# Transformer layer with cached windowed attention and top-two mixture of experts

A Trainium2 kernel in raw Bass, and a series of changes to it. Each change is traced through the code, then its result is given.

The kernel projects nine 128-row tiles into queries, keys and values, runs two sets of eight-head attention with cached keys, and adds the output to the residual rows. A router then picks two of 32 experts per row, and the vector and tensor engines build slot tables for blocks of 128 rows. A loop of 12 trips with four blocks each, guarded by `b < nb`, loads expert weights from the sync engine, gathers rows and scatter-adds results on gpsimd, and runs the matmuls through PSUM with scalar and vector copies. The SBUF buffers are hand-placed columns of `arena`, many of which later stages reuse, and PSUM is one tensor cut into eight banks. Only explicit semaphore counts order the engines and DMAs, some of them started with extra counts by `sem_inc`.

## The inputs

The reference program's inputs, by name, type and shape:

~~~text
x_prompt: float32 [1, 1024, 1024]
x_sample: float32 [1, 32, 1024]
cache_a_k: float32 [1, 1, 128, 2, 64]
cache_a_v: float32 [1, 1, 128, 2, 64]
cache_b_k: float32 [1, 1, 256, 8, 64]
cache_b_v: float32 [1, 1, 256, 8, 64]
norm1: float32 [1, 1024]
w_in: float32 [1, 1024, 2304]
q_norm_a: float32 [1, 64]
k_norm_a: float32 [1, 64]
q_norm_b: float32 [1, 64]
k_norm_b: float32 [1, 64]
sinks_a: float32 [1, 8]
rel_bias_b: float32 [1, 8, 257]
out_norm_a: float32 [1, 512]
out_norm_b: float32 [1, 512]
w_out: float32 [1, 1024, 1024]
norm2: float32 [1, 1024]
w_router_group: float32 [1, 1024, 4]
b_router_group: float32 [1, 4]
w_router_expert: float32 [1, 4, 1024, 8]
b_router_expert: float32 [1, 4, 8]
w_gate: float32 [1, 4, 8, 1024, 256]
w_up: float32 [1, 4, 8, 1024, 256]
w_down: float32 [1, 4, 8, 256, 1024]
~~~

## The kernel

This version passes the check below. Parts that the changes do not touch are left out, as marked.

~~~python
import numpy as np
import concourse.bass as bass
from concourse import mybir
from contextlib import ExitStack
F32 = mybir.dt.float32
BF16 = mybir.dt.bfloat16
I32 = mybir.dt.int32
ALU = mybir.AluOpType
ACT = mybir.ActivationFunctionType
AXX = mybir.AxisListType.X
D = 1024
P = 128
KD = D // P
SEQ, DEC = 1024, 32
NT = SEQ // P + 1
ROWS = NT * P
HD = 64
HEADS = 8
CACHE_A, CACHE_B = 128, 256
EPS = 1e-6
NG, NE, FF = 4, 32, 256
NR = NG + NE
NBLOCK = 48
NINFO = NBLOCK + 2
KW = 5 * P
EW = 2 * KD * FF + 2 * D
FAR = 1 << 20
BIG = 1e30
CHUNK = (512, 256, 512, 512, 512)
Z_BANK = (0, 1, 2, 3, 1)
CHUNK_AT = (0, 4096, 6144, 10240, 14336)
class Chain:
    def __init__(self, eng, sem):
        self.eng, self.sem, self.base, self.k, self.i, self.per = eng, sem, 0, 0, None, 0
    def enter(self, i, per):
        self.i, self.per, self.k, self.base = i, per, 0, self.base + self.k
    def leave(self, times):
        assert self.k == self.per, (self.k, self.per)
        self.base, self.k, self.i = self.base + times * self.per, 0, None
    def link(self, ins):
        ins.then_inc(self.sem, 1)
        self.k += 1
        v = self.base + self.k
        v = v if self.i is None else self.i * self.per + v
        self.eng.wait_ge(self.sem, v)
def tile_keys(t):
    if t == NT - 1:
        return ([(ROWS, CACHE_A), (SEQ, DEC)], [(ROWS, CACHE_B), (SEQ, DEC)])
    a, b = max(0, t - 1), max(0, t - 4)
    return ([(a * P, (t + 1 - a) * P)], [(b * P, (t + 1 - b) * P)])
def build(nc, d, o):
    ctx = ExitStack()
    with ctx:
        def sem(name):
            return ctx.enter_context(nc.semaphore(name))
        arena = ctx.enter_context(nc.sbuf_tensor("arena", [P, 52700], F32))
        ps = ctx.enter_context(nc.psum_tensor("ps", [P, 8 * 512], F32))
        top = [0]
        def place(n, at=None):
            a = top[0] if at is None else at
            if at is None:
                top[0] += n
            assert a + n <= 52700, (a, n)
            return arena[:, a:a + n]
# ... lines 65 to 76 left out
        psum_e = place(2 * 16).rearrange("p (b c) -> p b c", b=2)
        esink = place(HEADS)
        rden = place(16)
        sso, rso = place(2), place(2)
        ss2, rs2 = place(1), place(1)
        ctl = place(64).bitcast(I32)
        slot_token = place(NINFO).bitcast(I32)
        slot_weight = place(NINFO)
        gidx = place(4).bitcast(I32)
        qt = place(NT * D).rearrange("p (t g c) -> p t g c", t=NT, g=8)
        row = qt.rearrange("p t g c -> p t (g c)")
        free_from = top[0]
        KC = ROWS + CACHE_B
        ktb = place(4 * KC).rearrange("p (g c) -> p g c", g=4)
        KCA = ROWS + CACHE_A
        kta = place(KCA)
        vb = place((NT + 2) * 512).rearrange("p (t c) -> p t c", t=NT + 2)
        va = place((NT + 1) * P).rearrange("p (t c) -> p t c", t=NT + 1)
        region = top[0]
        w_in = place(KD * sum(CHUNK))
        xt = place(2 * D).rearrange("p (b k c) -> p b k c", b=2, k=KD)
        xr = place(2 * D).rearrange("p (b c) -> p b c", b=2)
        z = place(2 * 1664).rearrange("p (b c) -> p b c", b=2)
        sq = place(1664)
        top[0] = region
        bm = place(HEADS * KW).rearrange("p (h c) -> p h c", h=HEADS)
        maskb = place(KW)
# ... lines 104 to 126 left out
        def rt(n):
            return place(NT * n).rearrange("p (t c) -> p t c", t=NT)
# ... lines 129 to 133 left out
        cmp9 = place(NE * 9).rearrange("p (a b) -> p a b", b=9)
        nblk, excl, incl, basev = place(NE), place(NE), place(NE), place(NE)
        prod = place(NE * NE).rearrange("p (a b) -> p a b", a=NE)
        cmpb = place(NINFO * NE).rearrange("p (a b) -> p a b", b=NE)
        ctlf = place(64)
        slots = place(NT * 2).rearrange("p (t k) -> p t k", k=2)
        sloti = place(NT * 2).bitcast(I32).rearrange("p (t k) -> p t k", k=2)
        slotr = place(NT * 2).bitcast(I32).rearrange("p (t k) -> p t k", k=2)
        slotb = place(NT * 2).bitcast(I32).rearrange("p (t k) -> p t k", k=2)
        slotrf = place(NT * 2).rearrange("p (t k) -> p t k", k=2)
        slotbf = place(NT * 2).rearrange("p (t k) -> p t k", k=2)
        in_row = place(4 * P).rearrange("p (b c) -> p b c", b=4)
        in_block = place(4 * 2 * NINFO).rearrange("p (b a c) -> p b a c", b=4, a=2)
        rtop = top[0]
        assert rtop <= region
        dtop = [free_from]
        def dplace(n):
            dtop[0] += n
            return place(n, dtop[0] - n)
        wx = [dplace(EW) for _ in range(4)][::-1]
        assert rtop <= free_from + 2 * EW
        xg = dplace(4 * D).rearrange("p (b c) -> p b c", b=4)
        xgt = dplace(2 * D).rearrange("p (b k c) -> p b k c", b=2, k=KD)
        yb = dplace(2 * D).rearrange("p (b c) -> p b c", b=2)
        sil = dplace(FF).rearrange("p (b c) -> p b c", b=2)
        hd = dplace(FF).rearrange("p (b c) -> p b c", b=2)
        hdt = dplace(FF).rearrange("p (b c) -> p b c", b=2)
        def bank(n, a=0, b=512):
            return ps[:, n * 512 + a:n * 512 + b]
        o_ps = bank(5)
        def scores_at(u, width):
            return 0 if u % 2 == 0 else (1024 if width <= 512 else 1024 + 512 - KW)
        h2d = nc.dram_tensor("h2_rows", [ROWS, D], F32).ap()
        s_const = sem("constants_loaded")
        s_win = [sem(f"w_in{c}_loaded") for c in range(5)]
        s_xt = [sem(f"xt{j}_loaded") for j in range(2)]
        s_xr = [sem(f"xrow{j}_loaded") for j in range(2)]
        s_cache = sem("caches_loaded")
        s_maska = sem("mask_a_loaded")
        s_bload = sem("bias_and_mask_b_loaded")
        s_cload = sem("stage_c_weights_loaded")
        s_xc = [sem(f"residual{j}_loaded") for j in range(2)]
        s_rload = sem("routing_constants_loaded")
        s_xg = sem("xt_scaled")
# ... lines 178 to 216 left out
        s_v12 = sem("top2_difference")
        s_v12e = sem("top2_exp")
        s_mb = sem("membership_ready")
        s_cum = sem("positions_counted")
        s_ctl = sem("block_experts_ready")
        s_in = sem("slot_masks_made")
        s_inv = sem("slot_masks_used")
        s_slot = sem("slot_tables_ready")
        s_x2o = sem("residual_stored")
        s_w = [sem(f"expert_loaded{j}") for j in range(4)]
        s_g = [sem(f"rows_gathered{j}") for j in range(4)]
        s_gi = sem("indices_copied")
        s_xgz = sem("gather_buffers_cleared")
        s_bx = sem("rows_transposed")
        s_xa = sem("rows_t_copied_by_act")
        s_xv = sem("rows_t_copied_by_dve")
        s_gu = sem("gate_up_made")
        s_sil = sem("silu_ready")
        s_h = sem("hidden_ready")
        s_ht = sem("hidden_transposed")
        s_hta = sem("hidden_t_copied")
        s_y = sem("expert_out_made")
        s_ya = sem("expert_out_copied_by_act")
        s_yv = sem("expert_out_copied_by_dve")
        s_add = sem("expert_out_added")
        s_kv = sem("states_stored")
        s_dve = sem("dve_own")
        s_act = sem("act_own")
        s_pool = sem("pool_own")
        C_TR, C_H = 5, 3
        units = [(t, m, h) for t in range(NT) for m in (0, 1) for h in range(HEADS)]
        NU = len(units)
        def unit_info(u):
            t, m, h = units[u]
            segs = tile_keys(t)[m]
            tiles, c = [], 0
            for col, n in segs:
                for k in range(0, n, P):
                    tiles.append((c + k, (col + k) // P, min(P, n - k)))
                c += n
            return t, m, h, segs, tiles, c
        def first_bias(t, m):
            if t == NT - 1:
                return 0 if m == 0 else 2 * P
            return ((1 - min(t, 1)) if m == 0 else (4 - min(t, 4))) * P
        def pieces(do, u):
            for t in (u // 16 - 2, u // 16 - 1):
                if 0 <= t < NT:
                    do(t, u - 16 * (t + 1))
        block = ctx.enter_context(nc.Block())
        @block.sync
        def _(sp_):
            def load_x(t, j):
                sp_.dma_start(xt[:, j], d["xT"][t]).then_inc(s_xt[j], 16)
                sp_.dma_start(xr[:, j], d["x"][t]).then_inc(s_xr[j], 16)
# ... lines 272 to 300 left out
            def store_rows(t):
                sp_.wait_ge(s_x2, 2 * (t + 1))
                sp_.dma_start(o["y"][t * P:(t + 1) * P, :], row[:, t]).then_inc(s_x2o, 16)
                sp_.wait_ge(s_h2, t + 1)
                sp_.dma_start(h2d[t * P:(t + 1) * P, :], h2[:, t % 2]).then_inc(s_h2o[t % 2], 16)
# ... lines 306 to 316 left out
            for dst, name in ((c_valid, "valid"), (c_far, "far"), (c_token, "token"), (tri, "tri"), (ones, "ones")):
                sp_.dma_start(dst, d[name]).then_inc(s_rload, 16)
            sp_.dma_start(c_row, d["row"].partition_broadcast(P)).then_inc(s_rload, 16)
            sp_.wait_ge(s_ctl, 1)
            nb = sp_.value_load(ctl[0:1, NINFO:NINFO + 1], min_val=17, max_val=NBLOCK)
            with sp_.Fori(0, NBLOCK // 4) as i:
                for j in range(4):
                    with sp_.If(i * 4 + j < nb):
                        e = sp_.value_load(ctl[0:1, bass.ds(i * 4 + j, 1)], min_val=0, max_val=NE - 1)
                        if j == 2:
                            sp_.wait_ge(s_slot, 1)
                        sp_.wait_ge(s_y, i * 4 + j + 1)
                        sp_.dma_start(wx[j], d["wexp"][bass.ds(e, 1)].rearrange("a p c -> p (a c)")).then_inc(s_w[j], 16)
        @block.gpsimd
        def _(pool):
            nc.gpsimd.memset(eps, EPS).then_inc(s_eps, 1)
            pool.wait_ge(s_const, 16 * 6)
            gain = g1.unsqueeze(2).broadcast_to([P, KD, P])
            def scale_x(wait, j):
                pool.wait_ge(s_xt[j], wait)
                nc.gpsimd.tensor_tensor(xt[:, j], xt[:, j], gain, ALU.mult).then_inc(s_xg, 1)
            scale_x(16, 0)
            with pool.Fori(0, 4) as i:
                scale_x(i * 16 + 16, 1)
                scale_x(i * 16 + 32, 0)
            pool.wait_ge(s_pv, NU)
            pool.wait_ge(s_rv, NT)
            pool.wait_ge(s_h2o[0], 16 * 5)
            pool.wait_ge(s_h2o[1], 16 * 4)
            nc.gpsimd.memset(xg, 0.0).then_inc(s_xgz, 1)
            pool.wait_ge(s_slot, 1)
            nb = pool.value_load(ctl[0:1, NINFO:NINFO + 1], min_val=17, max_val=NBLOCK)
            pool.wait_ge(s_xgz, 1)
            pool.dma_start(yb[:, 0], d["x"][0]).then_inc(s_add, 16)
            pool.wait_ge(s_add, 16)
            pool.wait_ge(s_x2o, 16 * NT)
            chain = Chain(pool, s_pool)
            row_bound = pool.to_reg(ROWS - 1)
            def gather(b, j):
                chain.link(nc.gpsimd.tensor_copy(gidx[:, j:j + 1], slot_token[:, bass.ds(b, 1)]))
                pool.sem_inc(s_gi, 1)
                pool.indirect_dma_start(
                    out=xg[:, j], out_offset=None, in_=h2d,
                    in_offset=bass.IndirectOffsetOnAxis(ap=gidx[:, j:j + 1], axis=0),
                    bounds_check=row_bound, oob_is_err=False).then_inc(s_g[j], 16)
            gather(0, 0)
            gather(1, 1)
            with pool.Fori(0, NBLOCK // 4) as i:
                chain.enter(i, 4)
                for j in range(4):
                    b = i * 4 + j
                    with pool.If(b < nb):
                        pool.wait_ge(s_bx, b + 1)
                        pool.wait_ge(s_add, i * 64 + (16 * j + 16))
                        gather(b + 2, (j + 2) % 4)
                        pool.wait_ge(s_ya, b + 2)
                        pool.wait_ge(s_yv, b + 2)
                        pool.sem_inc(s_gi, 1)
                        pool.indirect_dma_start(
                            out=o["y"], out_offset=bass.IndirectOffsetOnAxis(ap=gidx[:, j:j + 1], axis=0),
                            in_=yb[:, j % 2], in_offset=None, bounds_check=row_bound,
                            oob_is_err=False, compute_op=ALU.add).then_inc(s_add, 16)
            added = pool.value_load(ctl[0:1, NINFO + 1:NINFO + 2], min_val=16, max_val=16 * (NBLOCK + 1))
            pool.wait_ge(s_add, added)
            pool.wait_ge(s_kv, 16 * 8)
        @block.scalar
        def _(act):
            for c in range(5):
                act.dma_start(w_in[:, CHUNK_AT[c]:CHUNK_AT[c] + KD * CHUNK[c]],
                              d["w_in"][:, CHUNK_AT[c]:CHUNK_AT[c] + KD * CHUNK[c]]).then_inc(s_win[c], 16)
                if c == 0:
                    act.dma_start(g1, d["g1"]).then_inc(s_const, 16)
                    act.dma_start(ident, d["ident"]).then_inc(s_const, 16)
                    act.dma_start(g64, d["g64"].partition_broadcast(P)).then_inc(s_const, 16)
                    act.dma_start(rope, d["rope"]).then_inc(s_const, 16)
                    act.dma_start(sinks, d["sinks"].partition_broadcast(P)).then_inc(s_const, 16)
                    act.dma_start(rbias, d["rbias"].partition_broadcast(P)).then_inc(s_const, 16)
            act.dma_start(ktb[:, :, ROWS:], d["ckb"]).then_inc(s_cache, 16)
            act.dma_start(kta[:, ROWS:], d["cka"]).then_inc(s_cache, 16)
            act.dma_start(vb[:, NT:, :], d["cvb"]).then_inc(s_cache, 16)
            act.dma_start(va[:, NT, :], d["cva"]).then_inc(s_cache, 16)
            chain = Chain(act, s_act)
            nc.scalar.preload_act_table_set("natural_log_exp_and_others")
            act.wait_ge(s_eps, 1)
            def rstd(out, ms):
                chain.link(nc.scalar.activation(out, ms, ACT.Ln, bias=eps))
                return nc.scalar.activation(out, out, ACT.Exp, scale=-0.5)
            act.sem_inc(s_zev, 5)
            act.sem_inc(s_tea, 2)
            act.sem_inc(s_ssx, 1)
            def square_x(wait, sq1, j):
                act.wait_ge(s_xr[j], wait)
                nc.scalar.activation(xr[:, j], xr[:, j], ACT.Square, scale=D ** -0.5,
                                     accum_out=ssx[:, j:j + 1]).then_inc(s_ssx, 5)
                act.wait_ge(s_ssx, sq1)
                rstd(rsx[:, j:j + 1], ssx[:, j:j + 1]).then_inc(s_rsx, 1)
            def chunks_out(t5, t4, t1, tt, j):
                act.wait_ge(s_rsx, t1)
                act.wait_ge(s_tr, t4)
                vbt = vb[:, tt, :] if isinstance(tt, int) else vb[:, bass.ds(tt, 1), :].rearrange("p a c -> p (a c)")
                vat = va[:, tt, :] if isinstance(tt, int) else va[:, bass.ds(tt, 1), :].rearrange("p a c -> p (a c)")
                for c, dst in enumerate((z[:, j, 0:512], None, z[:, j, 640:1152], z[:, j, 1152:1664], vbt)):
# ... lines 419 to 425 left out
            def heads_rstd(t1):
                act.wait_ge(s_ss26, t1)
                rstd(rs26, ss26).then_inc(s_rs26, 1)
            def transposes_out(t4, tt, col):
                act.wait_ge(s_tr, t4 + C_TR + 1)
                q = qt[:, tt, 0:4, :] if isinstance(tt, int) else qt[:, bass.ds(tt, 1), 0:4, :].rearrange("p a g c -> p (a g) c")
                nc.scalar.activation(q, bank(5).rearrange("p (g c) -> p g c", g=4), ACT.Copy,
                                     scale=HD ** -0.5).then_inc(s_tea, 1)
                act.wait_ge(s_tr, t4 + C_TR + 2)
                nc.scalar.activation(ktb[:, :, bass.ds(col, P)], bank(6).rearrange("p (g c) -> p g c", g=4),
                                     ACT.Copy).then_inc(s_tea, 1)
            square_x(16, 6, 0)
            chunks_out(0, C_TR - 4, 1, 0, 0)
# ... lines 439 to 470 left out
            def squares_out(t, m):
                chain.link(nc.scalar.activation(junk[:, 0:512], row[:, t, 512 * m:512 * m + 512], ACT.Square,
                                                scale=512 ** -0.5, accum_out=sso[:, m:m + 1]))
                rstd(rso[:, m:m + 1], sso[:, m:m + 1]).then_inc(s_so, 1)
            def act_pieces(t, g):
                if g == 5:
                    act.wait_ge(s_t1, 2 * t + 1)
                    nc.scalar.activation(ot[:, 0:4], bank(6).rearrange("p (g c) -> p g c", g=4), ACT.Copy).then_inc(s_ota, 1)
                if g == 15:
                    act.wait_ge(s_x2, 2 * (t + 1))
                    chain.link(nc.scalar.activation(junk, row[:, t], ACT.Square, scale=D ** -0.5, accum_out=ss2))
                    rstd(rs2, ss2).then_inc(s_s2, 1)
                if g == 18:
                    act.wait_ge(s_t2, 2 * t + 1)
                    nc.scalar.activation(h2t[:, 0:4], bank(6).rearrange("p (g c) -> p g c", g=4), ACT.Copy).then_inc(s_h2a, 1)
            for u in range(NU):
                t, m, h, segs, tiles, width = unit_info(u)
# ... lines 488 to 506 left out
            act.wait_ge(s_on, 2 * NT)
            squares_out(NT - 1, 1)
            for u in range(NU, NU + 21):
                pieces(act_pieces, u)
            act.wait_ge(s_gx, 1)
            nc.scalar.activation(gex, gex, ACT.Exp).then_inc(s_gxe, 1)
            act.wait_ge(s_v12, 1)
            nc.scalar.activation(e12, e12, ACT.Exp).then_inc(s_v12e, 1)
            act.sem_inc(s_ya, 1)
            nc.scalar.preload_act_table(ACT.Silu)
            act.wait_ge(s_slot, 1)
            nb = act.value_load(ctl[0:1, NINFO:NINFO + 1], min_val=17, max_val=NBLOCK)
            def rows_t_out(b3, jj):
                act.wait_ge(s_bx, b3)
                nc.scalar.activation(xgt[:, jj, 0:4], bank(2).rearrange("p (g c) -> p g c", g=4), ACT.Copy).then_inc(s_xa, 1)
            rows_t_out(3, 0)
            with act.Fori(0, NBLOCK // 4) as i:
                for j in range(4):
                    b = i * 4 + j
                    with act.If(b < nb):
                        act.wait_ge(s_h, i * 8 + (2 * j + C_H))
                        for f in range(2):
                            act.wait_ge(s_gu, i * 8 + (2 * j + f + 1))
                            nc.scalar.activation(sil[:, f], bank(f, 0, P), ACT.Silu).then_inc(s_sil, 1)
                        rows_t_out(i * 4 + (j + 4), (j + 1) % 2)
                        act.wait_ge(s_ht, i * 4 + (j + 1))
                        nc.scalar.activation(hdt, bank(4, 0, 256).rearrange("p (f c) -> p f c", f=2), ACT.Copy).then_inc(s_hta, 1)
                        act.wait_ge(s_y, i * 4 + (j + 5))
                        act.wait_ge(s_add, i * 64 + (16 * j + (16 if j == 0 else 0)))
                        nc.scalar.activation(yb[:, j % 2, 0:512], bank(5), ACT.Copy).then_inc(s_ya, 1)
        @block.vector
        def _(dve):
            chain = Chain(dve, s_dve)
            link = chain.link
            dve.sem_inc(s_tev, 2)
            dve.wait_ge(s_const, 16 * 6)
            def norm_z(t5, tt, t1, j):
                dve.wait_ge(s_zev, t5 + 4 + 5)
                zj = z[:, j]
                zh = zj.rearrange("p (h c) -> p h c", c=HD)
                sqh = sq.rearrange("p (h c) -> p h c", c=HD)
                link(nc.vector.tensor_tensor(sq, zj, zj, ALU.mult))
                link(nc.vector.tensor_reduce(ss26, sqh, AXX, ALU.add))
                nc.vector.tensor_scalar(ss26, ss26, 1.0 / HD, None, ALU.mult).then_inc(s_ss26, 1)
                dve.wait_ge(s_rs26, t1)
                link(nc.vector.tensor_tensor(sqh, zh, rs26.unsqueeze(2).broadcast_to([P, 26, HD]), ALU.mult))
                for a, (h0, h1) in enumerate(((0, 8), (8, 10), (10, 18), (18, 26))):
                    ins = nc.vector.tensor_tensor(zh[:, h0:h1], sqh[:, h0:h1],
                                                  g64[:, a:a + 1, :].broadcast_to([P, h1 - h0, HD]), ALU.mult)
# ... lines 556 to 565 left out
                nc.vector.tensor_tensor(x1, tmp[:, :, 0:8], tmp[:, :, 8:16], ALU.subtract)
                nc.vector.tensor_tensor(x2, tmp[:, :, 16:24], tmp[:, :, 24:32], ALU.add).then_inc(s_zn, 1)
            def transposes_out(t4, tt, col):
                dve.wait_ge(s_tr, t4 + C_TR + 3)
                q = qt[:, tt, 4:8, :] if isinstance(tt, int) else qt[:, bass.ds(tt, 1), 4:8, :].rearrange("p a g c -> p (a g) c")
                nc.vector.tensor_scalar(q, bank(7).rearrange("p (g c) -> p g c", g=4), HD ** -0.5, None,
                                        ALU.mult).then_inc(s_tev, 1)
                dve.wait_ge(s_tr, t4 + C_TR + 4)
                nc.vector.tensor_copy(kta[:, bass.ds(col, P)], bank(4, 0, P)).then_inc(s_tev, 1)
            norm_z(0, 0, 1, 0)
            with dve.Fori(0, 4) as i:
# ... lines 577 to 584 left out
            def copy_pt(u):
                _, _, _, _, tiles, _ = unit_info(u)
                cut = (len(tiles) + 1) // 2
                dve.wait_ge(s_pt, u + 1)
                if u >= 2:
                    dve.wait_ge(s_pv, u - 1)
                full = [x for x in tiles[:cut] if x[2] == P]
                assert len(full) == cut
                nc.vector.tensor_copy(pt[:, u % 2, 0:cut * P], bank(3, 0, cut * P)).then_inc(s_ptv, 1)
            def divide(t, m):
# ... lines 595 to 603 left out
                nc.vector.tensor_tensor(row[:, t, 512 * m:512 * m + 512].rearrange("p (h c) -> p h c", c=HD),
                                        o_ps.rearrange("p (h c) -> p h c", c=HD),
                                        r8.unsqueeze(2).broadcast_to([P, 8, HD]), ALU.mult).then_inc(s_on, 1)
            def norm_out(t, m):
                dve.wait_ge(s_so, 2 * t + m + 1)
                if t == 0 and m == 0:
                    dve.wait_ge(s_cload, 16 * 4)
                part = row[:, t, 512 * m:512 * m + 512]
                nc.vector.scalar_tensor_tensor(part, part, rso[:, m:m + 1], g_o[:, 512 * m:512 * m + 512],
                                               ALU.mult, ALU.mult).then_inc(s_og, 1)
            def dve_pieces(t, g):
                if g == 5:
                    dve.wait_ge(s_t1, 2 * t + 2)
                    nc.vector.tensor_copy(ot[:, 4:8], bank(7).rearrange("p (g c) -> p g c", g=4)).then_inc(s_otv, 1)
                if g in (10, 14):
# ... lines 619 to 622 left out
                    nc.vector.tensor_tensor(row[:, t, 512 * n:512 * n + 512], bank(6 + n),
                                            xc[:, t % 2, 512 * n:512 * n + 512], ALU.add).then_inc(s_x2, 1)
                if g == 16:
                    dve.wait_ge(s_s2, t + 1)
                    if t >= 2:
                        dve.wait_ge(s_h2o[t % 2], 16 * (t // 2))
                        dve.wait_ge(s_t2, 2 * (t - 1))
                    nc.vector.scalar_tensor_tensor(h2[:, t % 2], row[:, t], rs2, g2, ALU.mult, ALU.mult).then_inc(s_h2, 1)
                if g == 18:
                    dve.wait_ge(s_t2, 2 * t + 2)
                    nc.vector.tensor_copy(h2t[:, 4:8], bank(7).rearrange("p (g c) -> p g c", g=4)).then_inc(s_h2v, 1)
                if g == 20:
                    dve.wait_ge(s_r, t + 1)
                    nc.vector.tensor_tensor(logits[:, t], bank(6, 0, NR), rbias, ALU.add).then_inc(s_rv, 1)
            for u in range(NU):
                t, m, h, segs, tiles, width = unit_info(u)
# ... lines 639 to 662 left out
                nc.vector.tensor_scalar(negm[:, t % 2, c:c + 1], mx[:, u % 2:u % 2 + 1], -1.0, None,
                                        ALU.mult).then_inc(s_sp, 1)
                if u >= 2:
                    copy_pt(u - 2)
                if k == 7:
                    if t >= 1:
                        dve.wait_ge(s_on, 2 * t)
                    dve.wait_ge(s_sp, u + 1)
                    nc.vector.tensor_tensor(esink, sinks, negm[:, t % 2, 0:8], ALU.add).then_inc(s_nsk, 1)
                pieces(dve_pieces, u)
            copy_pt(NU - 2)
# ... lines 674 to 685 left out
            def wide(x, n):
                return x.broadcast_to([P, NT, n])
            def top_one(values, best, scratch, hot, iota, n):
                link(red(best, values, AXX, ALU.max))
                link(tt_(scratch, values, wide(best, n), ALU.is_lt))
                link(ts_(scratch, scratch, 1000.0, None, ALU.mult))
                link(tt_(scratch, scratch, iota, ALU.add))
                link(red(idx, scratch, AXX, ALU.min))
                link(tt_(hot, iota, wide(idx, n), ALU.is_equal))
# ... lines 695 to 709 left out
            tt_(e12, v2, v1, ALU.subtract).then_inc(s_v12, 1)
            link(tt_(eq, oh1, oh2, ALU.add))
            tt_(mb, eq, wide(c_valid.unsqueeze(2), NE), ALU.mult).then_inc(s_mb, 1)
            dve.wait_ge(s_cum, 1)
            link(nc.vector.tensor_copy(cntv, ps[:, NT * NE:NT * NE + NE]))
            link(tt_(cmp9, cntv.unsqueeze(2).broadcast_to([P, NE, 9]),
                     c_steps.unsqueeze(1).broadcast_to([P, NE, 9]), ALU.is_gt))
            link(red(nblk, cmp9, AXX, ALU.add))
            link(tt_(prod, c_tri32, nblk.unsqueeze(1).broadcast_to([P, NE, NE]), ALU.mult))
            link(red(excl, prod, AXX, ALU.add))
            link(tt_(incl, excl, nblk, ALU.add))
            link(tt_(cmpb[0:1], incl[0:1].unsqueeze(1).broadcast_to([1, NINFO, NE]),
                     c_block[0:1].unsqueeze(2).broadcast_to([1, NINFO, NE]), ALU.is_le))
            link(red(ctlf[0:1, 0:NINFO], cmpb[0:1], AXX, ALU.add))
            link(ts_(ctlf[0:1, 0:NINFO], ctlf[0:1, 0:NINFO], NE - 1.0, None, ALU.min))
            link(nc.vector.tensor_copy(ctlf[0:1, NINFO:NINFO + 1], incl[0:1, NE - 1:NE]))
            link(ts_(ctlf[0:1, NINFO + 1:NINFO + 2], incl[0:1, NE - 1:NE], 16.0, 16.0, ALU.mult, ALU.add))
            nc.vector.tensor_copy(ctl[0:1, 0:NINFO + 2], ctlf[0:1, 0:NINFO + 2]).then_inc(s_ctl, 1)
            link(ts_(basev, excl, float(P), None, ALU.mult))
            pos = ps[:, 0:NT * NE].rearrange("p (t c) -> p t c", t=NT)
            link(tt_(m32, pos, basev.unsqueeze(1).broadcast_to([P, NT, NE]), ALU.add))
            for k, oh in enumerate((oh1, oh2)):
                link(tt_(eq, oh, m32, ALU.mult))
                link(red(slots[:, :, k:k + 1], eq, AXX, ALU.add))
                link(tt_(slots[:, :, k:k + 1], slots[:, :, k:k + 1], c_far.unsqueeze(2), ALU.add))
            link(nc.vector.tensor_copy(sloti, slots))
            ts_(slotr, sloti, P - 1, None, ALU.bitwise_and)
            link(ts_(slotb, sloti, 7, None, ALU.logical_shift_right))
            nc.vector.tensor_copy(slotrf, slotr)
            link(nc.vector.tensor_copy(slotbf, slotb))
            dve.wait_ge(s_gxe, 1)
            link(red(gsum, gex, AXX, ALU.add))
            link(nc.vector.reciprocal(gp, gsum))
            dve.wait_ge(s_v12e, 1)
# ... lines 744 to 747 left out
            for n in range(2 * NT):
# ... lines 749 to 753 left out
                ts_(in_block[:, n % 4, 1], c_block, slotbf[:, t, k:k + 1], (v1, v2)[k][:, t], ALU.is_equal,
                    ALU.mult).then_inc(s_in, 1)
            dve.wait_ge(s_inv, 2 * NT)
            ts_(slot_token, bank(1, 0, NINFO), float(FAR), None, ALU.add)
            nc.vector.tensor_copy(slot_weight, bank(1, NINFO, 2 * NINFO)).then_inc(s_slot, 1)
            dve.sem_inc(s_yv, 1)
            dve.sem_inc(s_h, C_H)
            dve.wait_ge(s_slot, 1)
            nb = dve.value_load(ctl[0:1, NINFO:NINFO + 1], min_val=17, max_val=NBLOCK)
            def rows_t_out(b3, jj):
                dve.wait_ge(s_bx, b3)
                nc.vector.tensor_copy(xgt[:, jj, 4:8], bank(3).rearrange("p (g c) -> p g c", g=4)).then_inc(s_xv, 1)
            rows_t_out(3, 0)
            with dve.Fori(0, NBLOCK // 4) as i:
                for j in range(4):
                    b = i * 4 + j
                    with dve.If(b < nb):
                        gate = slot_weight[:, bass.ds(b, 1)]
                        for f in range(2):
                            dve.wait_ge(s_sil, i * 8 + (2 * j + f + 1))
                            nc.vector.scalar_tensor_tensor(hd[:, f], bank(f, P, 2 * P), gate,
                                                           sil[:, f], ALU.mult, ALU.mult).then_inc(s_h, 1)
                        rows_t_out(i * 4 + (j + 4), (j + 1) % 2)
                        dve.wait_ge(s_y, i * 4 + (j + 5))
                        dve.wait_ge(s_add, i * 64 + (16 * j + (16 if j == 0 else 0)))
                        nc.vector.tensor_copy(yb[:, j % 2, 512:1024], bank(6)).then_inc(s_yv, 1)
        @block.tensor
        def _(pe):
            mm = nc.tensor.matmul
            pe.sem_inc(s_z, 1)
            pe.sem_inc(s_tr, C_TR)
            def project(t5, t1, j, first=False):
                pe.wait_ge(s_xg, t1)
                for c in range(5):
                    if first:
                        pe.wait_ge(s_win[c], 16)
                    pe.wait_ge(s_zev, t5 + {1: 5, 4: 7}.get(c, c + 1))
                    for k in range(KD):
                        a = CHUNK_AT[c] + k * CHUNK[c]
                        ins = mm(bank(Z_BANK[c], 0, CHUNK[c]), xt[:, j, k, :], w_in[:, a:a + CHUNK[c]],
                                 start=(k == 0), stop=(k == KD - 1))
                    ins.then_inc(s_z, 1)
            def transposes(t2, t1, j):
                pe.wait_ge(s_zn, t1)
                for c0, n, bk, at, freed, v in ((0, 4, 5, 0, s_tea, 1), (1152, 4, 6, 0, s_tea, 2),
                                                (640, 4, 7, 0, s_tev, 1), (512, 1, 4, 0, s_tev, 2)):
                    pe.wait_ge(freed, t2 + v)
                    for g in range(n):
                        ins = nc.tensor.transpose(bank(bk, at + g * P, at + g * P + P), z[:, j, c0 + g * P:c0 + g * P + P], ident)
                    ins.then_inc(s_tr, 1)
# ... lines 804 to 835 left out
            def transpose_probs(u):
                t, m, h, segs, tiles, width = unit_info(u)
                pe.wait_ge(s_p, u + 1)
                if u >= 1:
                    pe.wait_ge(s_ptv, u)
                    pe.wait_ge(s_pta, u)
                cut = (len(tiles) + 1) // 2
                for i, (c, _, n) in enumerate(tiles):
                    dst = bank(3, i * P, i * P + P) if i < cut else bank(4, (i - cut) * P, (i - cut) * P + P)
                    ins = nc.tensor.transpose(dst[0:n], sp[:, u % 3, c:c + n], ident)
                ins.then_inc(s_pt, 1)
            def values(u):
                t, m, h, segs, tiles, width = unit_info(u)
                pe.wait_ge(s_ptv, u + 1)
                pe.wait_ge(s_pta, u + 1)
                if h == 0 and u >= 1:
                    pe.wait_ge(s_on, 2 * t + m)
                for i, (c, vt, n) in enumerate(tiles):
                    v = va[0:n, vt, (h // 4) * HD:(h // 4 + 1) * HD] if m == 0 else vb[0:n, vt, h * HD:(h + 1) * HD]
                    ins = mm(o_ps[:, h * HD:(h + 1) * HD], pt[0:n, u % 2, i * P:i * P + P], v,
                             start=(i == 0), stop=(i == len(tiles) - 1))
                ins.then_inc(s_pv, 1)
# ... lines 858 to 906 left out
            for t in range(NT):
                for s in range(t + 1):
                    mm(ps[:, t * NE:t * NE + NE], tri if s == t else ones, mb[:, s], start=(s == 0), stop=(s == t))
            for s in range(NT):
                ins = mm(ps[:, NT * NE:NT * NE + NE], ones, mb[:, s], start=(s == 0), stop=(s == NT - 1))
            ins.then_inc(s_cum, 1)
            for n in range(2 * NT):
                pe.wait_ge(s_in, n + 1)
                mm(bank(1, 0, 2 * NINFO), in_row[:, n % 4], in_block[:, n % 4].rearrange("p a c -> p (a c)"),
                   start=(n == 0), stop=(n == 2 * NT - 1)).then_inc(s_inv, 1)
            pe.sem_inc(s_y, 4)
            pe.sem_inc(s_bx, 2)
            pe.wait_ge(s_slot, 1)
            nb = pe.value_load(ctl[0:1, NINFO:NINFO + 1], min_val=17, max_val=NBLOCK)
            def rows_t(wait, jj):
                pe.wait_ge(s_g[jj], wait)
                for g in range(8):
                    ins = nc.tensor.transpose(bank(2 + g // 4, g % 4 * P, g % 4 * P + P), xg[:, jj, g * P:g * P + P], ident)
                ins.then_inc(s_bx, 1)
            rows_t(16, 0)
            with pe.Fori(0, NBLOCK // 4) as i:
                for j in range(4):
                    b = i * 4 + j
                    with pe.If(b < nb):
                        w = wx[j]
                        pe.wait_ge(s_w[j], i * 16 + 16)
                        pe.wait_ge(s_xa, i * 4 + (j + 1))
                        pe.wait_ge(s_xv, i * 4 + (j + 1))
                        pe.wait_ge(s_h, i * 8 + (2 * j + C_H))
                        for f in range(2):
                            for k in range(KD):
                                a = (f * KD + k) * FF
                                ins = mm(bank(f, 0, FF), xgt[:, j % 2, k], w[:, a:a + FF],
                                         start=(k == 0), stop=(k == KD - 1))
                            ins.then_inc(s_gu, 1)
                        rows_t(i * 16 + (32 if j == 3 else 16), (j + 1) % 4)
                        pe.wait_ge(s_h, i * 8 + (2 * j + 2 + C_H))
                        for f in range(2):
                            ins = nc.tensor.transpose(bank(4, f * P, f * P + P), hd[:, f], ident)
                        ins.then_inc(s_ht, 1)
                        pe.wait_ge(s_hta, i * 4 + (j + 1))
                        pe.wait_ge(s_ya, i * 4 + (j + 1))
                        pe.wait_ge(s_yv, i * 4 + (j + 1))
                        for n in range(2):
                            for f in range(2):
                                a = 2 * KD * FF + f * D + n * 512
                                ins = mm(bank(5 + n), hdt[:, f], w[:, a:a + 512], start=(f == 0), stop=(f == 1))
                        ins.then_inc(s_y, 1)
INS = ["xT", "x", "w_in", "g1", "ident", "g64", "rope", "sinks", "rbias", "ckb", "cka", "cvb", "cva", "bias", "maskb",
       "maska", "g_o", "w_out", "g2", "wr", "tri32", "steps", "block", "iota", "valid", "far", "token", "row",
       "tri", "ones", "wexp"]
OUTS = {"y": [ROWS, D], "ka_p": [P, P], "va_p": [P, P], "kb_p": [P, 4, 512], "vb_p": [P, 4, 512],
        "ka_s": [P, DEC], "va_s": [DEC, P], "kb_s": [P, 4, DEC], "vb_s": [DEC, 512]}
def kernel(**inputs):
    import ml_dtypes
    import concourse.bacc as bacc
    from concourse.bass_utils import run_bass_kernel_spmd
    a = {k: np.asarray(v) for k, v in inputs.items()}
    f32 = np.float32
    L = {}
# ... lines 967 to 969 left out
    L["x"] = x.reshape(NT, P, D)
    L["xT"] = np.ascontiguousarray(L["x"].reshape(NT, P, KD, P).transpose(0, 3, 2, 1))
    w = a["w_in"][0]
    pair = [p + 4 * s for p in range(4) for s in range(2)]
# ... lines 974 to 1022 left out
    for name in INS:
        arr = np.ascontiguousarray(L[name])
        arrays["in_" + name] = arr
        d[name] = nc.dram_tensor("in_" + name, arr.shape, mybir.dt.from_np(arr.dtype), kind="ExternalInput").ap()
    for name, shape in OUTS.items():
        o[name] = nc.dram_tensor("out_" + name, shape, F32, kind="ExternalOutput").ap()
# ... lines 1029 to 1031 left out
    def keys_b(k, n):
        return np.ascontiguousarray(k.transpose(2, 1, 0)).reshape(1, 1, n, 8, HD)
# ... lines 1034 to 1039 left out
~~~

## The check

Each version is built for the chip and then run in the instruction-level simulator with its race detector on. The run must end, and the outputs must be finite and agree with the reference within bounds. A version can fail by a data race (a PSUM bank conflict among them), a semaphore race, a deadlock, NaN or inf, wrong values, a read of memory that it has not written, or a refusal by the build. The simulator fills memory that was never written with NaN and refuses most reads of bytes that still belong to an earlier tile.

## Change 1, to the kernel above

~~~diff
--- before.py
+++ after.py
@@ -396,7 +396,6 @@
             act.dma_start(vb[:, NT:, :], d["cvb"]).then_inc(s_cache, 16)
             act.dma_start(va[:, NT, :], d["cva"]).then_inc(s_cache, 16)
             chain = Chain(act, s_act)
-            nc.scalar.preload_act_table_set("natural_log_exp_and_others")
             act.wait_ge(s_eps, 1)
             def rstd(out, ms):
                 chain.link(nc.scalar.activation(out, ms, ACT.Ln, bias=eps))
@@ -513,7 +512,6 @@
             act.wait_ge(s_v12, 1)
             nc.scalar.activation(e12, e12, ACT.Exp).then_inc(s_v12e, 1)
             act.sem_inc(s_ya, 1)
-            nc.scalar.preload_act_table(ACT.Silu)
             act.wait_ge(s_slot, 1)
             nb = act.value_load(ctl[0:1, NINFO:NINFO + 1], min_val=17, max_val=NBLOCK)
             def rows_t_out(b3, jj):
~~~

The change removes the two explicit activation table preloads, one before the first use of rstd and one before the expert loop. Two things are to be checked: whether the Ln and Exp activations issued through rstd find their functions in the active table set, and whether the Silu activations inside act.Fori and act.If have their table loaded on every path that reaches them.

`rstd` issues `nc.scalar.activation(out, ms, ACT.Ln, bias=eps)` through `chain.link` and then `ACT.Exp` in place on `out`. The deleted lines carry no `then_inc`, so no semaphore count changes, and `act.wait_ge(s_eps, 1)` still puts the first `Ln` after the write of `eps`. The Trainium skill's page "ScalarE: Activation LUTs" says that a compiler pass puts a table load before every activation that needs one, and that `natural_log_exp_and_others` holds both ln and exp. Both functions therefore find their entries.

`ACT.Silu` stands under `act.Fori(0, NBLOCK // 4)` and `act.If(b < nb)`. The last activations before the loop are the `Exp` on `e12` and the `Copy` in `rows_t_out(3, 0)`. By that page a load is put before every activation that needs one, so the body that holds `Silu` gets the load it needs whichever earlier branch was taken. A skipped body issues no `Silu`. `Copy` belongs to every set. The preloads bear on what the table loads cost, and no value depends on that.

Verdict: it passes the check.

Result: the version passed the check.

## Change 2, to the kernel above

This one passes the check and is taken as given; a later change starts from it.

~~~diff
--- before.py
+++ after.py
@@ -83,6 +83,7 @@
         slot_token = place(NINFO).bitcast(I32)
         slot_weight = place(NINFO)
         gidx = place(4).bitcast(I32)
+        sidx = place(2).bitcast(I32)
         qt = place(NT * D).rearrange("p (t g c) -> p t g c", t=NT, g=8)
         row = qt.rearrange("p t g c -> p t (g c)")
         free_from = top[0]
@@ -154,7 +155,7 @@
         assert rtop <= free_from + 2 * EW
         xg = dplace(4 * D).rearrange("p (b c) -> p b c", b=4)
         xgt = dplace(2 * D).rearrange("p (b k c) -> p b k c", b=2, k=KD)
-        yb = dplace(2 * D).rearrange("p (b c) -> p b c", b=2)
+        yb = dplace(4 * D).rearrange("p (b c) -> p b c", b=4)
         sil = dplace(FF).rearrange("p (b c) -> p b c", b=2)
         hd = dplace(FF).rearrange("p (b c) -> p b c", b=2)
         hdt = dplace(FF).rearrange("p (b c) -> p b c", b=2)
~~~

## Change 3, on top of change 2

~~~diff
--- before.py
+++ after.py
@@ -21,9 +21,10 @@
 NG, NE, FF = 4, 32, 256
 NR = NG + NE
 NBLOCK = 48
-NINFO = NBLOCK + 2
+NINFO = NBLOCK + 3
 KW = 5 * P
 EW = 2 * KD * FF + 2 * D
+W_PART = ((0, KD * FF), (KD * FF, 2 * KD * FF), (2 * KD * FF, EW))
 FAR = 1 << 20
 BIG = 1e30
 CHUNK = (512, 256, 512, 512, 512)
@@ -224,7 +225,7 @@
         s_inv = sem("slot_masks_used")
         s_slot = sem("slot_tables_ready")
         s_x2o = sem("residual_stored")
-        s_w = [sem(f"expert_loaded{j}") for j in range(4)]
+        s_w = [[sem(f"expert{j}_{part}_loaded") for part in ("half0", "half1", "down")] for j in range(4)]
         s_g = [sem(f"rows_gathered{j}") for j in range(4)]
         s_gi = sem("indices_copied")
         s_xgz = sem("gather_buffers_cleared")
@@ -326,8 +327,10 @@
                         e = sp_.value_load(ctl[0:1, bass.ds(i * 4 + j, 1)], min_val=0, max_val=NE - 1)
                         if j == 2:
                             sp_.wait_ge(s_slot, 1)
-                        sp_.wait_ge(s_y, i * 4 + j + 1)
-                        sp_.dma_start(wx[j], d["wexp"][bass.ds(e, 1)].rearrange("a p c -> p (a c)")).then_inc(s_w[j], 16)
+                        sp_.wait_ge(s_y, i * 8 + 2 * j + 2)
+                        for part, (c0, c1) in enumerate(W_PART):
+                            sp_.dma_start(wx[j][:, c0:c1], d["wexp"][bass.ds(e, 1), :, c0:c1].rearrange("a p c -> p (a c)")
+                                          ).then_inc(s_w[j][part], 16)
         @block.gpsimd
         def _(pool):
             nc.gpsimd.memset(eps, EPS).then_inc(s_eps, 1)
@@ -348,8 +351,8 @@
             pool.wait_ge(s_slot, 1)
             nb = pool.value_load(ctl[0:1, NINFO:NINFO + 1], min_val=17, max_val=NBLOCK)
             pool.wait_ge(s_xgz, 1)
-            pool.dma_start(yb[:, 0], d["x"][0]).then_inc(s_add, 16)
-            pool.wait_ge(s_add, 16)
+            pool.dma_start(yb[:, 0], d["x"][0]).then_inc(s_add, 64)
+            pool.wait_ge(s_add, 64)
             pool.wait_ge(s_x2o, 16 * NT)
             chain = Chain(pool, s_pool)
             row_bound = pool.to_reg(ROWS - 1)
@@ -724,7 +727,7 @@
             link(red(ctlf[0:1, 0:NINFO], cmpb[0:1], AXX, ALU.add))
             link(ts_(ctlf[0:1, 0:NINFO], ctlf[0:1, 0:NINFO], NE - 1.0, None, ALU.min))
             link(nc.vector.tensor_copy(ctlf[0:1, NINFO:NINFO + 1], incl[0:1, NE - 1:NE]))
-            link(ts_(ctlf[0:1, NINFO + 1:NINFO + 2], incl[0:1, NE - 1:NE], 16.0, 16.0, ALU.mult, ALU.add))
+            link(ts_(ctlf[0:1, NINFO + 1:NINFO + 2], incl[0:1, NE - 1:NE], 16.0, 64.0, ALU.mult, ALU.add))
             nc.vector.tensor_copy(ctl[0:1, 0:NINFO + 2], ctlf[0:1, 0:NINFO + 2]).then_inc(s_ctl, 1)
             link(ts_(basev, excl, float(P), None, ALU.mult))
             pos = ps[:, 0:NT * NE].rearrange("p (t c) -> p t c", t=NT)
@@ -775,9 +778,9 @@
                             nc.vector.scalar_tensor_tensor(hd[:, f], bank(f, P, 2 * P), gate,
                                                            sil[:, f], ALU.mult, ALU.mult).then_inc(s_h, 1)
                         rows_t_out(i * 4 + (j + 4), (j + 1) % 2)
-                        dve.wait_ge(s_y, i * 4 + (j + 5))
-                        dve.wait_ge(s_add, i * 64 + (16 * j + (16 if j == 0 else 0)))
-                        nc.vector.tensor_copy(yb[:, j % 2, 512:1024], bank(6)).then_inc(s_yv, 1)
+                        dve.wait_ge(s_y, i * 8 + (2 * j + 10))
+                        dve.wait_ge(s_add, i * 64 + (16 * j + 16))
+                        nc.vector.tensor_copy(yb[:, j, 512:1024], bank(6)).then_inc(s_yv, 1)
         @block.tensor
         def _(pe):
             mm = nc.tensor.matmul
@@ -915,7 +918,7 @@
                 pe.wait_ge(s_in, n + 1)
                 mm(bank(1, 0, 2 * NINFO), in_row[:, n % 4], in_block[:, n % 4].rearrange("p a c -> p (a c)"),
                    start=(n == 0), stop=(n == 2 * NT - 1)).then_inc(s_inv, 1)
-            pe.sem_inc(s_y, 4)
+            pe.sem_inc(s_y, 8)
             pe.sem_inc(s_bx, 2)
             pe.wait_ge(s_slot, 1)
             nb = pe.value_load(ctl[0:1, NINFO:NINFO + 1], min_val=17, max_val=NBLOCK)
@@ -924,35 +927,38 @@
                 for g in range(8):
                     ins = nc.tensor.transpose(bank(2 + g // 4, g % 4 * P, g % 4 * P + P), xg[:, jj, g * P:g * P + P], ident)
                 ins.then_inc(s_bx, 1)
+            def hidden_t(made, f):
+                pe.wait_ge(s_h, made)
+                nc.tensor.transpose(bank((4, 7)[f], 0, P), hd[:, f], ident).then_inc(s_ht, 1)
             rows_t(16, 0)
             with pe.Fori(0, NBLOCK // 4) as i:
                 for j in range(4):
                     b = i * 4 + j
                     with pe.If(b < nb):
                         w = wx[j]
-                        pe.wait_ge(s_w[j], i * 16 + 16)
                         pe.wait_ge(s_xa, i * 4 + (j + 1))
                         pe.wait_ge(s_xv, i * 4 + (j + 1))
                         pe.wait_ge(s_h, i * 8 + (2 * j + C_H))
                         for f in range(2):
+                            pe.wait_ge(s_w[j][f], i * 16 + 16)
                             for k in range(KD):
                                 a = (f * KD + k) * FF
                                 ins = mm(bank(f, 0, FF), xgt[:, j % 2, k], w[:, a:a + FF],
                                          start=(k == 0), stop=(k == KD - 1))
                             ins.then_inc(s_gu, 1)
+                        hidden_t(i * 8 + (2 * j + 1 + C_H), 0)
                         rows_t(i * 16 + (32 if j == 3 else 16), (j + 1) % 4)
-                        pe.wait_ge(s_h, i * 8 + (2 * j + 2 + C_H))
-                        for f in range(2):
-                            ins = nc.tensor.transpose(bank(4, f * P, f * P + P), hd[:, f], ident)
-                        ins.then_inc(s_ht, 1)
-                        pe.wait_ge(s_hta, i * 4 + (j + 1))
+                        hidden_t(i * 8 + (2 * j + 2 + C_H), 1)
+                        pe.wait_ge(s_w[j][2], i * 16 + 16)
                         pe.wait_ge(s_ya, i * 4 + (j + 1))
                         pe.wait_ge(s_yv, i * 4 + (j + 1))
-                        for n in range(2):
-                            for f in range(2):
+                        for f in range(2):
+                            pe.wait_ge(s_hta, i * 8 + (2 * j + 1 + f))
+                            for n in range(2):
                                 a = 2 * KD * FF + f * D + n * 512
                                 ins = mm(bank(5 + n), hdt[:, f], w[:, a:a + 512], start=(f == 0), stop=(f == 1))
-                        ins.then_inc(s_y, 1)
+                                if f == 1:
+                                    ins.then_inc(s_y, 1)
 INS = ["xT", "x", "w_in", "g1", "ident", "g64", "rope", "sinks", "rbias", "ckb", "cka", "cvb", "cva", "bias", "maskb",
        "maska", "g_o", "w_out", "g2", "wr", "tri32", "steps", "block", "iota", "valid", "far", "token", "row",
        "tri", "ones", "wexp"]
~~~

The change splits each expert load into three parts with their own semaphores, transposes and consumes the hidden halves separately, doubles the s_y counts, and rotates yb in dve over four slots. Two things are to be checked: whether the scalar engine's s_ht and s_y waits and s_hta increments match the tensor engine's counts, and whether every writer and reader of yb uses the same slot and s_add threshold.

`hidden_t` adds to `s_ht` twice per block, and `pe.sem_inc(s_y, 8)` starts `s_y` at 8. The scalar engine keeps `act.wait_ge(s_ht, i * 4 + (j + 1))`, one `s_hta` per block and `act.wait_ge(s_y, i * 4 + (j + 5))`. In block 0 it copies `hdt` and raises `s_hta` to 1. Its wait for `s_y` at 5 is met by the initial 8, so it reads `bank(5)` into `yb[:, 0, 0:512]`. The tensor engine, with `s_ya` at its initial 1, last waits for `s_hta` at 1 before it starts the f = 0 matmul into bank 5. That increment stands before the scalar read, so nothing orders read and write. Two engines meet in one bank on all partitions, a data race.

Other faults come later. The f = 1 matmuls need `s_hta` at 2, which act gives only in block 1 after `s_gu` reaches 3, and that increment lies behind the same tensor wait: a deadlock. For `yb`, dve writes slot `j` while act and the scatter use `j % 2`, which differ for j = 2 and j = 3. The f = 0 matmul precedes both.

Verdict: it fails with a data race.

Result: the version failed with a data race.

~~~text
PsumBankConflict: PSUM bank conflict (core 0): PE WRITE(ps) and the earlier Activation READ(ps) both use PSUM bank 5, partitions 0-31, and nothing orders them: the earlier instruction is Activation instruction #520 and engine PE is only synchronized with Activation instructions through #519. Two engines may not access one 2048-byte PSUM bank within the same 32-partition quadrant at the same time, reads included and whether or not their bytes overlap (here partitions 0-127 on Activation and 0-127 on PE): the bank is one single-ported RAM per partition and the hardware does not arbitrate. On trn2 the NEFF runs to completion and NRT reports TRAINIUM_NC_ERROR_TYPE_PSUM_COLLISION (NRT_EXEC_COMPLETED_WITH_ERR, code 1004), a colliding read can return corrupted data and a colliding Activation or DVE write is mostly dropped; measured for every pairing of a PE write, an Activation read or write and a DVE read or write in one block, clean across quadrants and across banks. Order the two with a semaphore wait, or put them on different banks. (neuron-cc's scheduler fences such pairs, in a pass concourse does not run; Tile serializes the accesses to each PSUM bank.)
[cut]
~~~

## Change 4, to the kernel above

~~~diff
--- before.py
+++ after.py
@@ -923,13 +923,15 @@
                 for g in range(8):
                     ins = nc.tensor.transpose(bank(2 + g // 4, g % 4 * P, g % 4 * P + P), xg[:, jj, g * P:g * P + P], ident)
                 ins.then_inc(s_bx, 1)
+            def hidden_t(made, f):
+                pe.wait_ge(s_h, made)
+                nc.tensor.transpose(bank((4, 7)[f], 0, P), hd[:, f], ident).then_inc(s_ht, 1)
             rows_t(16, 0)
             with pe.Fori(0, NBLOCK // 4) as i:
                 for j in range(4):
                     b = i * 4 + j
                     with pe.If(b < nb):
                         w = wx[j]
-                        pe.wait_ge(s_w[j], i * 16 + 16)
                         pe.wait_ge(s_xa, i * 4 + (j + 1))
                         pe.wait_ge(s_xv, i * 4 + (j + 1))
                         pe.wait_ge(s_h, i * 8 + (2 * j + C_H))
~~~

The change defines a helper hidden_t on the tensor engine, which nothing calls, and removes the wait on s_w[j] at the head of each expert block. Two things are to be checked: whether the increments and waits of s_h and s_ht still match with hidden_t uncalled, and whether every matmul that reads wx[j] is ordered after the DMA that fills it.

`hidden_t` holds `pe.wait_ge(s_h, made)` and an increment of `s_ht`, but both are issued only when the function is called. The loop keeps its own two transposes into `bank(4, f * P, f * P + P)` with one `ins.then_inc(s_ht, 1)` per block, and act waits for `i * 4 + (j + 1)`. The counts of `s_h` and `s_ht` therefore still match.

The sync engine fills `wx[j]` by a DMA of 6144 columns that adds 16 to `s_w[j]`. Before the matmuls of block 0 the tensor engine now waits for `s_xa` at 1, `s_xv` at 1 and `s_h` at 3. The first two follow the copies of the gathered rows, and the third is met by `dve.sem_inc(s_h, C_H)`. None of them follows the weight load. `s_y` runs the other way, from the tensor engine to the sync engine, and for `wx[j]` protects only the refill. A DMA's full semaphore count shows that its data has landed, and nobody waits for any count of `s_w`. The f = 0, k = 0 matmul into `bank(0, 0, FF)` reads `w[:, 0:256]` of `wx[0]` unordered with the DMA's write, which is a data race.

Verdict: it fails with a data race.

Result: the version failed with a data race.

~~~text
RaceCondition: Single-core race (core 0)
READ(arena) without proper synchronization with prior op WRITE(arena) that updates expert_loaded0 to 16, but this READ only waited on expert_loaded0 >= 0. The prior op is SDMA packets on HWDGE queue of SP (qSPDynamicHW) engines 0,1,2,3,4,5,6,7,8,9,10,11,12,13,14,15 (#70 on engine 0).
Prior Instruction I-216 :  SP DMACopy out=[dt.float32@arena_set+28873:[[52700, 128], [1, 6144]], R64[SP_bcreg0_lo:SP_bcreg0_hi]] in=[dt.float32@in_wexp_set:R[SP_tmp_214][[6144, 128], [1, 6144]], R64[SP_bcreg0_lo:SP_bcreg0_hi]] queue=qSPDynamicHW mode=Copy oob_is_err=True cce_op=AluOpType.bypass single_packet=False ant_dge_precooked=True  update:S[expert_loaded0]+=16
[cut]
~~~

## Change 5, on top of change 1

~~~diff
--- before.py
+++ after.py
@@ -144,14 +144,12 @@
         slotbf = place(NT * 2).rearrange("p (t k) -> p t k", k=2)
         in_row = place(4 * P).rearrange("p (b c) -> p b c", b=4)
         in_block = place(4 * 2 * NINFO).rearrange("p (b a c) -> p b a c", b=4, a=2)
-        rtop = top[0]
-        assert rtop <= region
+        assert top[0] <= region
         dtop = [free_from]
         def dplace(n):
             dtop[0] += n
             return place(n, dtop[0] - n)
-        wx = [dplace(EW) for _ in range(4)][::-1]
-        assert rtop <= free_from + 2 * EW
+        wx = dplace(4 * EW).rearrange("p (b c) -> p b c", b=4)
         xg = dplace(4 * D).rearrange("p (b c) -> p b c", b=4)
         xgt = dplace(2 * D).rearrange("p (b k c) -> p b k c", b=2, k=KD)
         yb = dplace(2 * D).rearrange("p (b c) -> p b c", b=2)
@@ -323,10 +321,8 @@
                 for j in range(4):
                     with sp_.If(i * 4 + j < nb):
                         e = sp_.value_load(ctl[0:1, bass.ds(i * 4 + j, 1)], min_val=0, max_val=NE - 1)
-                        if j == 2:
-                            sp_.wait_ge(s_slot, 1)
                         sp_.wait_ge(s_y, i * 4 + j + 1)
-                        sp_.dma_start(wx[j], d["wexp"][bass.ds(e, 1)].rearrange("a p c -> p (a c)")).then_inc(s_w[j], 16)
+                        sp_.dma_start(wx[:, j], d["wexp"][bass.ds(e, 1)].rearrange("a p c -> p (a c)")).then_inc(s_w[j], 16)
         @block.gpsimd
         def _(pool):
             nc.gpsimd.memset(eps, EPS).then_inc(s_eps, 1)
@@ -926,7 +922,7 @@
                 for j in range(4):
                     b = i * 4 + j
                     with pe.If(b < nb):
-                        w = wx[j]
+                        w = wx[:, j]
                         pe.wait_ge(s_w[j], i * 16 + 16)
                         pe.wait_ge(s_xa, i * 4 + (j + 1))
                         pe.wait_ge(s_xv, i * 4 + (j + 1))
~~~

The change makes wx one buffer with its slots in ascending order, and drops the s_slot wait before the j == 2 load and the assertion on rtop. Two things are to be checked: whether loads into wx[:, 0] and wx[:, 1] start only after the last access to routing buffers in those columns, such as in_row and in_block, and whether wx[:, 2] and wx[:, 3] cover only columns already free.

`wx` now starts at `free_from`, so `wx[:, 0]` and `wx[:, 1]` take its first 12288 columns. The version it starts from satisfied `rtop <= free_from + 2 * EW`, so `in_row` and `in_block`, the last buffers before `rtop`, lie in them. The tensor engine reads both in 18 matmuls into bank 1, each adding to `s_inv` on completion. Only dve waits for all 18, before it raises `s_slot`. The two loads wait for `s_ctl`, raised before the masks are made, and for `s_y` at `j + 1`. `s_y` comes from `pe.sem_inc(s_y, 4)`, a sequencer operation after the loop. The Trainium skill's page "PSUM — Partial Sum Buffer" says that such an increment waits only for dispatch of earlier engine instructions. The last matmuls can still be reading when the weight DMA writes over `in_row` and `in_block`: a data race.

`wx[:, 2]` and `wx[:, 3]` cover `free_from` + 12288 to + 24576. Those columns held `wx[1]` and `wx[0]` before, loaded first under the same `s_ctl` and the same `sem_inc`, so they are free. The fault lies where the first two slots cover `in_row` and `in_block`.

Verdict: it fails with a data race.

Result: the version failed with a data race.

~~~text
RaceCondition: Single-core race (core 0)
WRITE(arena) without proper synchronization with prior op READ(arena) which is PE instruction #1900, but this WRITE is only synchronized with PE instructions through #1897. The current op is SDMA packets on HWDGE queue of SP (qSPDynamicHW) engines 0,1,2,3,4,5,6,7,8,9,10,11,12,13,14,15 (#71 on engine 0).
Prior Instruction I-6497 :  PE Matmult wait:S[slot_masks_made]>=17 out=[dt.float32@ps_set+512:[[4096, 128], [1, 100]]] in=[dt.float32@arena_set+17368:[[52700, 128], [1, 100]], dt.float32@arena_set+16856:[[52700, 128], [1, 128]]] start_tensor_calc=False stop_tensor_calc=False tile_size=(128, 128) tile_position=(0, 0)  update:S[slot_masks_used]++1
[cut]
~~~
